# A change to a kernel

A Trainium2 kernel in raw Bass. Each change is traced through the code before it is run; then its result is given, and at the end why.

## The inputs

From the reference program:

~~~python
D_MODEL = 1024
BATCH = 1
SEQ = 512
DEPTH = 1
CTX_LEN = 256
GRID_W = 64
EPS = 1e-6
DN_HEADS = 8
DN_DK = 128
DN_DV = 128
DN_QK = DN_HEADS * DN_DK
DN_V = DN_HEADS * DN_DV
DN_CONV = 3
DN_CHUNK = 64
ATTN_HEADS = 8
ATTN_KV_HEADS = 2
ATTN_GROUP = ATTN_HEADS // ATTN_KV_HEADS
ATTN_DH = 128
ATTN_Q = ATTN_HEADS * ATTN_DH
ATTN_KV = ATTN_KV_HEADS * ATTN_DH
Q_BLOCK = 128
ROPE_THETA = 10000.0
ROPE_FREQS = ATTN_DH // 4
FFN_HIDDEN = 2816
FFN_RES_WEIGHT = 0.5
N_MOD = 9
IN_SIZES = (2 * DN_QK + DN_V, DN_V, 4 * DN_HEADS, ATTN_Q, 2 * ATTN_KV, 2 * D_MODEL)
IN_W = 2 * DN_QK + DN_V + DN_V + 4 * DN_HEADS + ATTN_Q + 2 * ATTN_KV + 2 * D_MODEL
kernel_name = 'hybrid_deltanet_gqa_macaron_prefix_block'
_drawn_inputs = setup_inputs
def setup_inputs(seed: int = 0) -> dict:
    key = jax.random.key(seed)
    ks = jax.random.split(key, 28)
    f32 = jnp.float32
    def nrm(i, shape, std):
        return std * jax.random.normal(ks[i], shape, f32)
    def gain(i, shape):
        return 1.0 + 0.1 * jax.random.normal(ks[i], shape, f32)
    dt = jnp.exp(jax.random.uniform(ks[15], (DEPTH, 2, DN_HEADS), f32, math.log(1e-3), math.log(1e-1)))
    return {
        'x': nrm(0, (BATCH, SEQ, D_MODEL), 1.0),
        'c': nrm(1, (BATCH, D_MODEL), 1.0),
        'ctx': nrm(2, (BATCH, CTX_LEN, D_MODEL), 1.0),
        'c_ctx': nrm(3, (D_MODEL,), 1.0),
        'w_mod': nrm(4, (DEPTH, D_MODEL, N_MOD * D_MODEL), 0.5 * D_MODEL ** -0.5),
        'b_mod': nrm(5, (DEPTH, N_MOD * D_MODEL), 0.01),
        'ffn1_pre': gain(6, (DEPTH, D_MODEL)),
        'ffn1_post': gain(7, (DEPTH, D_MODEL)),
        'ffn1_w_gu': nrm(8, (DEPTH, D_MODEL, 2 * FFN_HIDDEN), D_MODEL ** -0.5),
        'ffn1_w_down': nrm(9, (DEPTH, FFN_HIDDEN, D_MODEL), FFN_HIDDEN ** -0.5),
        'mix_pre': gain(10, (DEPTH, D_MODEL)),
        'mix_post': gain(11, (DEPTH, D_MODEL)),
        'w_in': nrm(12, (DEPTH, D_MODEL, IN_W), D_MODEL ** -0.5),
        'dn_conv': nrm(13, (DEPTH, DN_CONV, 2 * DN_QK + DN_V), DN_CONV ** -0.5),
        'dn_a_log': jnp.log(jax.random.uniform(ks[14], (DEPTH, 2, DN_HEADS), f32, 1.0, 16.0)),
        'dn_dt_bias': dt + jnp.log(-jnp.expm1(-dt)),
        'dn_out_norm': gain(16, (DEPTH, DN_DV)),
        'w_dn_out': nrm(17, (DEPTH, DN_V, D_MODEL), DN_V ** -0.5),
        'attn_q_norm': gain(18, (DEPTH, ATTN_DH)),
        'attn_k_norm': gain(19, (DEPTH, ATTN_DH)),
        'w_attn_out': nrm(20, (DEPTH, ATTN_Q, D_MODEL), ATTN_Q ** -0.5),
        'w_out': nrm(21, (DEPTH, D_MODEL, D_MODEL), D_MODEL ** -0.5),
        'ffn2_pre': gain(22, (DEPTH, D_MODEL)),
        'ffn2_post': gain(23, (DEPTH, D_MODEL)),
        'ffn2_w_gu': nrm(24, (DEPTH, D_MODEL, 2 * FFN_HIDDEN), D_MODEL ** -0.5),
        'ffn2_w_down': nrm(25, (DEPTH, FFN_HIDDEN, D_MODEL), FFN_HIDDEN ** -0.5),
    }
def setup_inputs(seed=0):
    import zlib
    import numpy as np
    out = dict(_drawn_inputs(seed))
    spreads = {}
    factors = {'b_mod': 3.823,
     'ffn1_post': 3.426,
     'attn_q_norm': 8.0,
     'attn_k_norm': 8.0,
     'ffn2_pre': 2.87,
     'ffn2_post': 3.91,
     'dn_out_norm': 3.493}
    for name, (base, spread) in spreads.items():
        noise = np.random.default_rng([zlib.crc32(name.encode()), seed]).standard_normal(out[name].shape)
        drawn = base * np.exp(spread * noise) if base else spread * noise
        out[name] = jnp.asarray(drawn.astype(out[name].dtype))
    for name, factor in factors.items():
        out[name] = (out[name] * factor).astype(out[name].dtype)
    return out
~~~

## The kernel

This version passes the check below. Parts that the changes do not touch are left out, as marked.

~~~python
import numpy as np
import concourse.bass as bass
from concourse import mybir
from concourse.alu_op_type import AluOpType as ALU
from contextlib import ExitStack
ACT = mybir.ActivationFunctionType
AX = mybir.AxisListType
F32 = mybir.dt.float32
F32R = mybir.dt.float32r
BF16 = mybir.dt.bfloat16
I32 = mybir.dt.int32
P = 128
D = 1024
KT = D // P
CTX, SEQ = 256, 512
T = CTX + SEQ
NC_CTX, NC_X = CTX // P, SEQ // P
NCH = NC_CTX + NC_X
EPS = 1e-6
H = 8
HKV = 2
DH = 128
HID = 2816 // P
# ... lines 24 to 29 left out
B_V = B_QKV + 1 + N_ITEM
B_DN = B_V + HKV
B_MERGE = B_DN + 4 * H
B_OUT = B_MERGE + 4 * KT
B_FFN2 = B_OUT + KT
NBLK = B_FFN2 + N_FFN
N_MOD = 72
N_MOD0 = 16
N_BOTH = 40
MOD_ITERS = {("up", 0): 4, ("down", 0): 2, ("up", 1): 4, ("down", 1): 2, ("up", 2): 2, ("down", 2): 0}
# ... lines 40 to 46 stand in the diff
V_C = V_DT + 1
NV = V_C + 2 * KT
G_CONV, G_BETA, G_GC, G_BEG, G_KD, G_DCY = 0, 9, 21, 33, 45, 57
NG = 69
class Blk:
    def __init__(self, base, it, j):
        at = base + j
        self.n = at + it * 4
        self.raw = at % RING
        self.pair = at % 2
        self.turn = at // 2 + it * 2
        self.load = at // RING + it
        self.base, self.it, self.j = base, it, j
    def ahead(self, d):
        return Blk(self.base, self.it, self.j + d)
def build(nc, W, WMOD, XT, VEC, CONV, CA, CB, OUT, XS, GR):
    ctx = ExitStack()
    with ctx:
        base0 = 16512
        def at(name, kb, shape, dt=F32):
            return nc.alloc_sbuf_tensor_at(name, [P] + shape, dt, offset=base0 + int(kb * 1024))
# ... lines 68 to 70 left out
        w_hi = at("w_hi", 16, [2, KT, P], F32R)
        w_lo = at("w_lo", 24, [2, KT, P], F32R)
        h_hi = at("h_hi", 32, [KT, T], F32R)
        h_lo = at("h_lo", 56, [KT, T], F32R)
        ca = at("ca", 80, [5, P])
        vec = at("vec", 82.5, [NV])
# ... lines 77 to 80 left out
        gall = at("gall", 85, [H, NG])
        cb = at("cb", 87.5, [14 * P + 2 * SEQ])
        w_mod = at("w_mod", 87.5, [2, KT, P])
        ident, ones, tri_le, tri_ge, swap = (ca[:, i, :] for i in range(5))
# ... lines 85 to 93 left out
        sg = at("sg", 196, [T])
# ... lines 95 to 127 left out
        bg = at("bg", 196, [NCH, 48])
        bgt = at("bgt", 197.25, [3, 96])
        o_dn = at("o_dn", 116, [H, SEQ])
        g_row = at("g_row", 94, [2, NCH, P])
        g_out = at("g_out", 198.5, [P])
        d_l = at("d_l", 132, [2, NCH, P])
        d_t = at("d_t", 138, [2, NCH, P])
        d_r = at("d_r", 144, [2, NCH, P])
# ... lines 136 to 142 stand in the diff
        d_qd = at("d_qd", 178, [2, NC_X, P])
        d_ktok = at("d_ktok", 182, [NCH, P])
        d_vtok = at("d_vtok", 185, [NCH, P])
        d_sq = at("d_sq", 182, [SEQ + T])
        d_c = at("d_c", 188, [3, T + 2])
# ... lines 148 to 156 stand in the diff
        oat_lo = at("oat_lo", 148, [H, SEQ], F32R)
        odn_hi = at("odn_hi", 164, [H, SEQ], F32R)
        odn_lo = at("odn_lo", 180, [H, SEQ], F32R)
        m_hi = at("m_hi", 100, [KT, SEQ], F32R)
        m_lo = at("m_lo", 116, [KT, SEQ], F32R)
# ... lines 162 to 168 left out
        ps = ctx.enter_context(nc.psum_tensor("ps", [P, 8, 512], F32))
        S = {}
        def s(name):
            if name not in S:
                S[name] = sem(name)
            return S[name]
        w_loaded = [s(f"w_loaded{i}") for i in range(RING)]
        wmod_loaded = [s(f"wmod_loaded{i}") for i in range(2)]
        psum_read = [s(f"psum_read{i}") for i in range(2)]
        SQ = {0: 0, 2: 1, 4: 2}
        segs_all = [(0, CTX, 0), (CTX, T, 1)]
        segs_x = [(CTX, T, 1)]
        def bank(blk, seg):
            b = 2 * blk.pair + seg
            return ps[:, b, 0:(CTX, SEQ)[seg]]
# ... lines 184 to 192 left out
        def all_read(eng, blocks):
            for p_ in range(2):
                eng.wait_ge(psum_read[p_], (blocks + 1 - p_) // 2 + 1)
# ... lines 196 to 205 left out
        def _(sp):
# ... lines 207 to 240 left out
        def _(g):
            g.sem_inc(psum_read[0], 1)
            g.sem_inc(psum_read[1], 1)
            g.sem_inc(s("g_ready"), 1)
            g.sem_inc(s("o_at"), 1)
            g.sem_inc(s("head_done"), 1)
# ... lines 247 to 262 left out
            def rows_load(h):
                g.dma_start(g_row[:].rearrange("p d c n -> p (d c n)"),
                            GR[bass.ds(h, 1)].rearrange("b r n -> b (r n)").to_broadcast([P, 2 * NCH * P])).then_inc(s("d_row"), 16)
# ... lines 266 to 280 left out
            g.wait_ge(s("cb_loaded"), 16)
            g.wait_ge(s("o_at"), H + 1)
            g.memset(d_up[:], 0.0).then_inc(s("d_up0"), 1)
            g.memset(zeros[:], 0.0)
            g.tensor_scalar(no_tri[:], tri2, -1.0, -30000.0, ALU.add, ALU.mult).then_inc(s("zeros"), 1)
# ... lines 286 to 297 stand in the diff
                g.wait_ge(s("t_set"), h * 3 + 3)
                level(1)
                level(2)
                for lv in range(3, LEVELS):
                    if lv == 3:
                        g.wait_ge(s("d_qk"), h * 2 + 2)
                    if lv in (3, 4):
                        d = lv - 3
                        g.wait_ge(s("d_qe"), h * 2 + (d + 1))
                        g.tensor_tensor(d_qd[:, d], d_qd[:, d],
                                        d_c[:, 0, CTX + 2:T + 2].rearrange("p (c n) -> p c n", c=NC_X),
                                        ALU.mult).then_inc(s("d_qd"), 1)
                    if lv == 5:
                        g.wait_ge(s("d_tokc"), h * 2 + 2)
                    if lv in (5, 6):
                        d = lv - 5
                        g.tensor_tensor(d_kd[:, d], d_ktok[:], bc(hc[:, G_KD + 6 * d:G_KD + 6 * d + 6]),
                                        ALU.mult).then_inc(s("d_kd"), 1)
# ... lines 316 to 318 left out
                g.tensor_tensor(d_l[:, 0], d_vtok[:], bc(hc[:, G_BETA:G_BETA + 6]), ALU.mult).then_inc(s("d_vb"), 1)
# ... lines 320 to 322 left out
            g.wait_ge(s("gemm_done"), B_OUT)
# ... lines 324 to 326 left out
        def _(a):
            zero, one, eps, eps_q = (small[:, i:i + 1] for i in range(4))
            def split(b):
                a.wait_ge(w_loaded[b.raw], (b.load + 1) * 16)
                a.activation(w_hi[:, b.pair], raw[:, b.raw], ACT.Copy).then_inc(s("w_hi"), 1)
            def step(b):
                a.wait_ge(s("gemm_done"), b.n + 1)
                if not (isinstance(b.n, int) and b.n + 2 >= NBLK):
                    split(b.ahead(2))
            def read_out(b, dst, seg_list, func=ACT.Copy):
                for lo, hi, sg_ in seg_list:
                    last = a.activation(dst(lo, hi), bank(b, sg_), func)
                last.then_inc(psum_read[b.pair], 1)
# ... lines 340 to 365 left out
            def pre_norm(r, p, lo):
# ... lines 367 to 372 left out
                for k in range(KT):
# ... lines 374 to 380 left out
                    for l, h_, sg_ in (segs_all if lo == 0 else segs_x):
                        last = a.activation(n_t2[:, k % 2, l:h_], n_t[:, k % 2, l:h_], ACT.Identity,
                                            bias=mod[:, 8 * mi + k, sg_:sg_ + 1], scale=drv[:, 2 * p, k, sg_:sg_ + 1])
# ... lines 384 to 429 left out
            def item_take(i):
# ... lines 431 to 433 left out
                for l, h_, sg_ in (segs_all if w == T else segs_x):
                    o_ = l - (T - w)
# ... lines 436 to 503 left out
            for j in range(HKV):
                a.wait_ge(s("at_vt"), j + 1)
                a.activation(a_v[:, :, j, :].rearrange("p (b c) n -> p b c n", b=2),
                             ps[:, 2 * j:2 * j + 2, 0:384].rearrange("p b (c n) -> p b c n", c=3), ACT.Copy).then_inc(s("at_vc"), 1)
# ... lines 508 to 513 left out
            def out_head(n):
                a.wait_ge(s("at_pv"), n + 1)
                a.activation(o_at[:, n, :], ps[:, 2 + n % 2, 0:SEQ], ACT.Copy).then_inc(s("o_at"), 1)
            for i in range(4 * H):
                t = i % 4
                a.wait_ge(s("at_max"), i + 1)
                a.activation(a_p[:, i % 2, :].rearrange("p (b n) -> p b n", b=2),
                             ps[:, 4 + 2 * (i % 2):6 + 2 * (i % 2), 0:384],
                             ACT.Exp, bias=a_m[:, 1, t:t + 1], scale=DH ** -0.5,
# ... lines 523 to 526 left out
                    out_head(i // 4 - 1)
            evac_pt(4 * H - 1)
            out_head(H - 1)
            def take(b):
                a.wait_ge(s("gemm_done"), b.n + 1)
# ... lines 532 to 538 stand in the diff
            def take_first(b):
                a.wait_ge(s("gemm_done"), b.n + 1)
# ... lines 541 to 575 stand in the diff
                a.wait_ge(s("gemm_done"), b[3].n + 1)
                a.activation(d_z[:], bank(b[3], 1), ACT.Silu).then_inc(psum_read[b[3].pair], 1)
                a.preload_act_table_set(LOG_SET)
                a.wait_ge(s("d_tok"), h * 2 + 1)
                a.activation(d_ktok[:, 0:3].rearrange("p c n -> p (c n)"), ps[:, 2, 0:384], ACT.Copy)
                a.activation(d_ktok[:, 3:6].rearrange("p c n -> p (c n)"), ps[:, 7, 0:384], ACT.Copy).then_inc(s("d_tokc"), 1)
                split(b[3].ahead(2))
                a.wait_ge(s("d_tok"), h * 2 + 2)
                a.activation(d_vtok[:].rearrange("p (b c) n -> p b (c n)", b=2), ps[:, 0:2, 0:384], ACT.Copy).then_inc(s("d_tokc"), 1)
                a.wait_ge(s("t_open"), h + 1)
                for gr in range(3):
                    a.wait_ge(s("t_set"), h * 3 + gr + 1)
                    a.activation(ps[:, TRB[gr], 0:2 * P], d_q[:, 1, 2 * gr:2 * gr + 2].rearrange("p c n -> p (c n)"),
# ... lines 589 to 633 stand in the diff
            def gate(blk, i):
                a.activation(m_s[:, i, :], bank(blk, 1), ACT.Sigmoid).then_inc(psum_read[blk.pair], 1)
            def merged(it):
                a.wait_ge(s("merged"), it + 1)
                a.activation(m_hi[:, bass.ds(it, 1), :].rearrange("p a n -> p (a n)"), m_b[:], ACT.Copy).then_inc(s("m_rounded"), 1)
# ... lines 639 to 641 left out
            step(Blk(B_MERGE, 0, 1))
            gate(Blk(B_MERGE, 0, 1), 1)
            a.wait_ge(s("head_done"), H + 1)
            for k in range(H):
                a.activation(odn_hi[:, k], o_dn[:, k], ACT.Copy).then_inc(s("o_rounded"), 1)
# ... lines 647 to 658 left out
            def out_proj(it):
                for j in range(4):
# ... lines 661 to 663 left out
                    a.activation((m_a, m_b)[j % 2][:], bank(blk, 1), ACT.Square).then_inc(s("ysq"), 1)
                    read_out(blk, lambda l, h_: cols(Y, Y2, 1, bass.ds(it * 4 + j, 1), l, h_), segs_x)
            a.wait_ge(s("gemm_done"), B_OUT)
# ... lines 667 to 677 left out
        def _(v):
            def split(b):
                v.wait_ge(s("w_hi"), b.n + 1)
                v.tensor_tensor(w_lo[:, b.pair], raw[:, b.raw], w_hi[:, b.pair].bitcast(F32), ALU.subtract)\
                 .then_inc(s("w_split"), 1)
            def step(b):
                if not (isinstance(b.n, int) and b.n + 2 >= NBLK):
                    split(b.ahead(2))
# ... lines 686 to 715 left out
            def mod_sums(u0, u1, bank_, c0=0):
                bias = vec[:, V_BMOD + u0:V_BMOD + u1].unsqueeze(2).to_broadcast([P, u1 - u0, 2 - c0])
# ... lines 718 to 736 left out
            def post_norm(r, p, lo):
                v.wait_ge(s("rstd"), r + 1)
                v.wait_ge(s("h_ready"), KT * (p + 1))
                def scaled(k):
                    if k >= 4:
                        v.wait_ge(s("x_new"), KT * p + k - 3)
                    v.tensor_tensor(n_y[:, k % 4, lo:T], cols(Y, Y2, p, k, lo, T), n_rs[:, lo:T], ALU.mult).then_inc(s("yn"), 1)
# ... lines 744 to 816 left out
            zero, one, eps, eps_q = (small[:, i:i + 1] for i in range(4))
# ... lines 818 to 833 left out
            def scaled(k):
                if k >= 2:
                    v.wait_ge(s("h_full"), k - 1)
                v.tensor_tensor(n_t[:, k % 2], X[:, k], n_rs[:], ALU.mult).then_inc(s("nrm_ready"), 1)
# ... lines 838 to 852 left out
            def item_norm(i):
# ... lines 854 to 857 left out
                o_ = CTX if i < HKV else 0
# ... lines 859 to 920 left out
            def gates_tables():
# ... lines 922 to 929 left out
                last.then_inc(s("gall"), 1)
# ... lines 931 to 961 left out
            for i in range(4 * H):
# ... lines 963 to 967 left out
                v.tensor_scalar(a_m[:, 1, t:t + 1], a_m[:, 0, t:t + 1], -DH ** -0.5, None, ALU.mult)\
# ... lines 969 to 972 left out
            def bc(x):
                return x.unsqueeze(2).to_broadcast([P, x.shape[1], P])
            v.wait_ge(s("gall"), 1)
            v.wait_ge(s("conv_loaded"), 16)
            v.wait_ge(s("d_up0"), 1)
            def split_attention(k0, k1):
# ... lines 979 to 1012 stand in the diff
                v.wait_ge(s("d_rstd"), h + 1)
# ... lines 1014 to 1019 stand in the diff
                v.wait_ge(s("d_eb1"), h + 1)
                v.sem_inc(s("d_halves"), 1)
                v.copy_predicated(d_t[:, 0], tri_le.bitcast(I32).unsqueeze(1).to_broadcast([P, NCH, P]), d_t[:, 1])\
                 .then_inc(s("d_pack"), 1)
                v.wait_ge(s("d_pack"), h + 1)
                v.wait_ge(s("d_kk"), h + 1)
                v.tensor_tensor(d_l[:, 0].rearrange("p (b c) n -> p b (c n)", b=2),
                                d_t[:, 0].rearrange("p (b c) n -> p b (c n)", b=2), ps[:, 4:6, 0:384], ALU.mult)\
                 .then_inc(s("d_l"), 1)
                v.wait_ge(s("d_l"), h + 1)
                for gr in range(3):
# ... lines 1031 to 1033 left out
                    v.wait_ge(s("t_off"), h * 3 + gr + 1)
                    v.tensor_tensor(x, x, ident.unsqueeze(1).to_broadcast([P, 2, P]), ALU.add).then_inc(s("t_set"), 1)
                def masked(i):
                    lv, gr = i // 3 + 1, i % 3
                    v.wait_ge(s("sv_t"), h * 21 + (i + 1))
                    v.tensor_tensor(d_w[:, gr], ps[:, TRB[gr], :].rearrange("p (c n) -> p c n", c=4),
                                    tri_mask[:, lv - 1, :].unsqueeze(1).to_broadcast([P, 4, P]), ALU.mult).then_inc(s("sv_w"), 1)
                def attn_mul(d):
                    v.wait_ge(s("d_kq"), h + 1)
                    v.wait_ge(s("d_e2"), h * 2 + (d + 1))
                    v.tensor_tensor(d_at[:, d].rearrange("p c n -> p (c n)"), d_r[:, d, 0:NC_X].rearrange("p c n -> p (c n)"),
# ... lines 1045 to 1112 stand in the diff
            def gated(blk, dst, i):
                gate = blk.ahead(-2)
                v.wait_ge(psum_read[gate.pair], gate.turn + 2)
                v.wait_ge(s("gemm_done"), blk.n + 1)
                v.tensor_tensor(dst[:], bank(blk, 1), m_s[:, i, :], ALU.mult).then_inc(psum_read[blk.pair], 1)
            def merged(it):
                v.wait_ge(psum_read[Blk(B_MERGE, it, 3).pair], Blk(B_MERGE, it, 3).turn + 2)
                v.tensor_tensor(m_b[:], m_a[:], m_b[:], ALU.add).then_inc(s("merged"), 1)
                v.wait_ge(s("m_rounded"), it + 1)
                v.tensor_tensor(m_lo[:, bass.ds(it, 1), :].rearrange("p a n -> p (a n)"), m_b[:],
                                m_hi[:, bass.ds(it, 1), :].rearrange("p a n -> p (a n)").bitcast(F32), ALU.subtract)\
# ... lines 1124 to 1126 left out
            for k in range(H):
                v.wait_ge(s("o_rounded"), H + k + 1)
                v.tensor_tensor(odn_lo[:, k], o_dn[:, k], odn_hi[:, k].bitcast(F32), ALU.subtract).then_inc(s("o_split"), 1)
# ... lines 1130 to 1143 left out
            def out_proj(it):
                for j in range(4):
                    step(Blk(B_OUT, it, j))
                    if not (isinstance(it, int) and it == KT // 4 - 1 and j == 3):
                        v.wait_ge(s("ysq"), it * 4 + (KT + j + 1))
                        v.wait_ge(s("ysq_used"), it * 4 + (8 + j + 2))
                        v.tensor_tensor(y_acc[:, CTX:T], y_acc[:, CTX:T], (m_a, m_b)[j % 2][:], ALU.add).then_inc(s("ysq_used"), 1)
# ... lines 1151 to 1158 left out
        def _(pe):
            def mm(out, lhsT, rhs, start=True, stop=True):
                return pe.matmul(out, lhsT, rhs, start=start, stop=stop)
            def add(out, lhsT, rhs):
                return pe.matmul(out, lhsT, rhs, start=False, stop=True, skip_group_check=True)
# ... lines 1164 to 1224 left out
            def ffn(i, b0, seg_list, mod_from=None):
                u0 = mod_from
                pairs = i * HID
                for kind, b, n, c, hid in ffn_parts(b0):
                    if kind == "up":
                        def body(it, b=b, u0=u0, c=c):
                            first = c == 0 and isinstance(it, int)
# ... lines 1232 to 1374 left out
            pe.wait_ge(s("o_at"), H + 1)
            def merge_gemm(it, j):
                hi, lo, off = ((h_hi, h_lo, 0), (h_hi, h_lo, 0), (oat_hi, oat_lo, CTX), (odn_hi, odn_lo, CTX))[j]
                gemm(Blk(B_MERGE, it, j), hi, lo, segs_x, off=off, ready=(s("o_split"), H * (j - 2)) if j >= 2 else None)
            def dn_gemm(h, j):
# ... lines 1380 to 1388 stand in the diff
                dn_gemm(h, 3)
                off = [c * P + (2 if c >= NC_CTX else 0) for c in range(NCH)]
                def tokens(i):
                    for c in range(NCH):
                        last = pe.transpose(ps[:, ((2, 7), (0, 1))[i][c // 3], P * (c % 3):P * (c % 3) + P],
                                             d_c[:, 1 + i, off[c]:off[c] + P], ident)
                    last.then_inc(s("d_tok"), 1)
                pe.wait_ge(s("d_qk"), h * 2 + 1)
                for c in range(NCH):
                    kc = d_c[:, 1, off[c]:off[c] + P]
                    last = mm(ps[:, 4 + c // 3, P * (c % 3):P * (c % 3) + P], kc, kc)
                last.then_inc(s("d_kk"), 1)
                pe.wait_ge(psum_read[b[2].pair], b[2].turn + 2)
# ... lines 1402 to 1407 left out
                pe.wait_ge(psum_read[b[3].pair], b[3].turn + 2)
                pe.wait_ge(s("d_silu"), h * 3 + 3)
                tokens(1)
                pe.wait_ge(s("d_l"), h + 1)
# ... lines 1412 to 1419 left out
                for gr in range(3):
                    tr = ps[:, TRB[gr], :]
                    pe.wait_ge(s("t_ps"), h * 3 + gr + 1)
# ... lines 1423 to 1426 left out
                def mid(i):
                    lv, gr = i // 3 + 1, i % 3
                    if i == 1 and not final:
                        pe.wait_ge(psum_read[nx.pair], nx.turn + 2)
# ... lines 1431 to 1436 left out
                def grow(i):
                    lv, gr = i // 3 + 1, i % 3
                    pe.wait_ge(s("sv_qc"), h * 18 + (i + 1))
                    for k in range(2):
                        q_, w_ = d_q[:, 0, 2 * gr + k], d_w[:, gr, k]
                        last = add(ps[:, TRB[gr], P * (2 + k):P * (3 + k)], w_, q_)
                        if lv < LEVELS - 1:
                            last = add(ps[:, TRB[gr], P * k:P * k + P], q_, w_)
                    last.then_inc(s("sv_t"), 1)
                for i in range(18):
                    mid(i)
# ... lines 1448 to 1513 stand in the diff
            for j in range(1, 4):
                merge_gemm(0, j)
            def merge(it):
                for j in range(4):
                    merge_gemm(it, j)
            with pe.Fori(1, KT, 1) as it:
                merge(it)
            def out_proj(it):
                for j in range(4):
                    gemm(Blk(B_OUT, it, j), m_hi, m_lo, segs_x, off=CTX, ready=(s("m_ready"), 0) if j == 0 else None)
# ... lines 1524 to 1528 left out
ORDER = [list(range(NCH)), list(range(NC_CTX))[::-1] + list(range(NC_CTX, NCH))[::-1]]
# ... lines 1530 to 1560 left out
def _ffn_blocks(w_gu, w_down):
    gu = _tiles(w_gu)
    out, hid = [], 0
    for n in FCH:
        pair = np.stack([gu[hid:hid + n], gu[HID + hid:HID + hid + n]], 1)
# ... lines 1566 to 1568 left out
def layout(i):
# ... lines 1570 to 1587 left out
    vec = np.concatenate([col(i[n][0]) for n in ("ffn1_pre", "ffn1_post", "mix_pre", "mix_post", "ffn2_pre", "ffn2_post",
                                                 "b_mod", "attn_q_norm", "attn_k_norm", "dn_out_norm")] + [gates, cc], 1)
    conv = i["dn_conv"][0].reshape(3, 3, H, P).transpose(3, 2, 1, 0).reshape(P, H, 9)
# ... lines 1591 to 1605 left out
~~~

## The check

Each version is built for the chip and then run in the instruction-level simulator with its race detector on. The run must end, and the outputs must be finite and agree with the reference within bounds. A version can fail by a data race, a semaphore race, a deadlock, NaN or inf, wrong values, a read of memory that it has not written, or a refusal by the build. The simulator fills memory that was never written with NaN and refuses most reads of bytes that still belong to an earlier tile.

## Change 1, to the kernel above

~~~diff
--- before.py
+++ after.py
@@ -40,7 +40,7 @@
 MOD0_PAIRS = 6
 LEVELS = 7
 LOG_SET, SILU_SET, SIGMOID_SET = "natural_log_exp_and_others", "silu_and_others", "sigmoid_and_others"
-TRB, UB, WB = (4, 5, 7), (0, 2, 4), (1, 3, 5)
+TRB = (4, 5, 7)
 V_PRE1, V_POST1, V_PREM, V_POSTM, V_PRE2, V_POST2 = range(0, 48, 8)
 V_BMOD = 48
 V_QN, V_KN, V_DN, V_ALOG, V_DT = range(V_BMOD + N_MOD, V_BMOD + N_MOD + 5)
@@ -136,7 +136,8 @@
         d_q = at("d_q", 150, [2, NCH, P])
         d_s = [at(f"d_s{i}", 156 + 3 * i, [NCH, P]) for i in range(2)]
         d_w = at("d_w", 162, [3, 4, P])
-        d_wc = at("d_wc", 162, [2, NCH, P])
+        d_vn = at("d_vn", 150, [2, 2, P])
+        d_os = at("d_os", 162, [SEQ])
         d_kd = at("d_kd", 168, [2, NCH, P])
         d_rs = at("d_rs", 168, [SEQ + T])
         d_at = at("d_at", 174, [2, NC_X, P])
@@ -148,9 +149,10 @@
         d_up = at("d_up", 197.125, [T + 4])
         d_z = at("d_z", 200.25, [SEQ])
         d_st = at("d_st", 202.25, [2, P])
-        d_vn = at("d_vn", 203.25, [2, P])
+        d_rhs = at("d_rhs", 203.25, [2, P])
         d_o = at("d_o", 204.25, [SEQ])
         hc = at("hc", 206.25, [NG])
+        hn = at("hn", 207.5, [NG])
         zeros = at("zeros", 206.75, [P], BF16)
         no_tri = at("no_tri", 207, [2, P], BF16)
         oat_hi = at("oat_hi", 132, [H, SEQ], F32R)
@@ -286,12 +288,12 @@
             def bc(x):
                 return x.unsqueeze(2).to_broadcast([P, x.shape[1], P])
             def head(h, final):
+                g.wait_ge(s("d_e1"), h * 2 + 2)
+                g.tensor_tensor(d_t[:, 1], d_t[:, 1], bc(hn[:, G_BETA + 6:G_BETA + 12]), ALU.mult).then_inc(s("d_eb1"), 1)
                 if not final:
                     g.wait_ge(s("d_diff"), h * 2 + 2)
                     g.wait_ge(s("d_qe"), h * 2 + 2)
                     rows_load(h + 1)
-                g.wait_ge(s("d_e1"), h * 2 + 2)
-                g.tensor_tensor(d_t[:, 1], d_t[:, 1], bc(hc[:, G_BETA + 6:G_BETA + 12]), ALU.mult).then_inc(s("d_eb1"), 1)
                 def level(lv):
                     g.tensor_tensor(d_s[lv % 2][:], d_l[:, 0], off_mask[:, lv, :].unsqueeze(1).to_broadcast([P, NCH, P]),
                                     ALU.mult).then_inc(s("lvl"), 1)
@@ -532,7 +534,6 @@
                 a.wait_ge(s("conv"), b.it * 3 + (4 if b.j == 5 else b.j))
                 a.activation(d_up[:, 1:CTX + 1], bank(b, 0), ACT.Copy)
                 a.activation(d_up[:, CTX + 3:T + 3], bank(b, 1), ACT.Copy).then_inc(psum_read[b.pair], 1)
-                split(b.ahead(2))
             def round_attention(k0, k1):
                 for k in range(k0, k1):
                     a.activation(oat_hi[:, k], o_at[:, k], ACT.Copy).then_inc(s("o_rounded"), 1)
@@ -541,35 +542,38 @@
                 a.wait_ge(s("conv"), b.it * 3 + 3)
                 a.activation(d_up[:, CTX + 3:T + 3], bank(b, 1), ACT.Copy).then_inc(psum_read[b.pair], 1)
                 split(b.ahead(2))
-            def decays(h):
-                for d in range(2):
-                    a.wait_ge(s("d_mn"), h * 4 + (2 * d + 1))
-                    a.activation(d_t[:, d], d_t[:, d], ACT.Exp).then_inc(s("d_e1"), 1)
-                    a.wait_ge(s("d_mn"), h * 4 + (2 * d + 2))
-                    a.activation(d_r[:, d, 0:NC_X], d_r[:, d, 0:NC_X], ACT.Exp, scale=-1.0).then_inc(s("d_e2"), 1)
-                    if d == 0:
-                        a.wait_ge(s("d_row"), h * 16 + 16)
-                    a.activation(d_qd[:, d], g_row[:, d, NC_CTX:], ACT.Exp).then_inc(s("d_qe"), 1)
-            def dn_head(h, final):
-                b = [Blk(B_DN, h, j) for j in range(4)]
+            def decay(h, d):
+                a.wait_ge(s("d_mn"), h * 4 + (2 * d + 1))
+                a.activation(d_t[:, d], d_t[:, d], ACT.Exp).then_inc(s("d_e1"), 1)
+            def decay_out(h, d):
+                a.wait_ge(s("d_mn"), h * 4 + (2 * d + 2))
+                a.activation(d_r[:, d, 0:NC_X], d_r[:, d, 0:NC_X], ACT.Exp, scale=-1.0).then_inc(s("d_e2"), 1)
+            def activate(h, ahead):
                 a.preload_act_table_set(SILU_SET)
+                a.wait_ge(s("conv"), h * 3 + 1)
                 a.activation(d_c[:, 0, CTX + 2:], d_c[:, 0, CTX + 2:], ACT.Silu).then_inc(s("d_silu"), 1)
                 a.wait_ge(s("d_silu"), h * 3 + 1)
                 a.activation(d_sq[:, 0:SEQ], d_c[:, 0, CTX + 2:], ACT.Square)
+                split(ahead)
                 a.wait_ge(s("conv"), h * 3 + 2)
                 a.activation(d_c[:, 1, :], d_c[:, 1, :], ACT.Silu).then_inc(s("d_silu"), 1)
                 a.wait_ge(s("d_silu"), h * 3 + 2)
                 a.activation(d_sq[:, SEQ:SEQ + CTX], d_c[:, 1, 0:CTX], ACT.Square)
                 a.activation(d_sq[:, SEQ + CTX:], d_c[:, 1, CTX + 2:], ACT.Square).then_inc(s("d_sq"), 1)
                 a.preload_act_table_set(LOG_SET)
+            def dn_head(h, final):
+                b = [Blk(B_DN, h, j) for j in range(4)]
                 take(b[2])
                 a.wait_ge(s("d_ss"), h + 1)
-                a.wait_ge(s("head_done"), h + 1)
                 a.activation(d_rs[:, 0:SEQ], ps[:, 4, :], ACT.Ln, bias=eps_q, scale=float(DH))
                 a.activation(d_rs[:, SEQ:SEQ + CTX], ps[:, 5, 0:CTX], ACT.Ln, bias=eps)
                 a.activation(d_rs[:, SEQ + CTX:], ps[:, 6, :], ACT.Ln, bias=eps).then_inc(s("d_ln"), 1)
                 a.wait_ge(s("d_ln"), h * 2 + 1)
                 a.activation(d_rs[:], d_rs[:], ACT.Exp, scale=-0.5).then_inc(s("d_rstd"), 1)
+                split(b[2].ahead(2))
+                a.wait_ge(s("d_row"), h * 16 + 16)
+                for d in range(2):
+                    a.activation(d_qd[:, d], g_row[:, d, NC_CTX:], ACT.Exp).then_inc(s("d_qe"), 1)
                 a.preload_act_table_set(SILU_SET)
                 a.wait_ge(s("conv"), h * 3 + 3)
                 a.activation(d_c[:, 2, :], d_c[:, 2, :], ACT.Silu).then_inc(s("d_silu"), 1)
@@ -589,45 +593,46 @@
                                  ACT.Copy).then_inc(s("t_ps"), 1)
                 if not final:
                     take_first(Blk(B_DN, h, 4))
-                def scaled(i):
-                    d, c = i // NCH, i % NCH
-                    if d < 2:
-                        x = a.activation(d_t[:, d, c], d_ktok[:, c], ACT.Identity, scale=hc[:, G_BEG + 6 * d + c:G_BEG + 6 * d + c + 1])
-                    else:
-                        x = a.activation(d_l[:, 1, c], d_vtok[:, c], ACT.Identity, scale=hc[:, G_BETA + 6 + c:G_BETA + 7 + c])
+                def scaled(c):
+                    x = a.activation(d_l[:, 1, c], d_vtok[:, c], ACT.Identity, scale=hc[:, G_BETA + 6 + c:G_BETA + 7 + c])
                     if c == NCH - 1:
-                        x.then_inc(s("d_kb" if d < 2 else "d_vb"), 1)
+                        x.then_inc(s("d_vb"), 1)
                 a.wait_ge(s("d_tokc"), h * 2 + 2)
                 for i in range(18):
                     a.wait_ge(s("sv_q"), h * 18 + (i + 1))
                     a.activation(d_q[:, 0, 2 * (i % 3):2 * (i % 3) + 2].rearrange("p c n -> p (c n)"), ps[:, 2 + i % 2, 0:2 * P],
                                  ACT.Copy).then_inc(s("sv_qc"), 1)
-                    scaled(i)
-                for gr in range(3):
-                    a.wait_ge(s("uw"), h * 3 + gr + 1)
-                    a.activation(d_q[:, :, 2 * gr:2 * gr + 2].rearrange("p d c n -> p d (c n)"),
-                                 ps[:, UB[gr], :].rearrange("p (d n) -> p d n", d=2), ACT.Copy).then_inc(s("u_c"), 1)
-                a.wait_ge(s("sc_o"), h * 8 + 8)
-                a.activation(d_o[:], ps[:, 3, :], ACT.Copy).then_inc(s("od_copy"), 1)
-                a.wait_ge(s("od_sum"), h + 1)
-                a.activation(d_sq[:, 0:SEQ], d_o[:], ACT.Square).then_inc(s("od_sq"), 1)
+                    if i < NCH:
+                        scaled(i)
+                    if not final and i in (6, 7, 12, 13):
+                        (decay if i % 2 == 0 else decay_out)(h + 1, (i - 6) // 6)
+                for t in range(NCH):
+                    for d in range(2):
+                        a.wait_ge(s("sc_t"), h * 12 + 2 * t + d + 1)
+                        a.activation(d_vn[:, d, t % 2], ps[:, 4 + d, P:2 * P], ACT.Copy, scale=-1.0 if t else 1.0).then_inc(s("sc_n"), 1)
                 if not final:
-                    decays(h + 1)
                     take(Blk(B_DN, h, 5))
+                a.wait_ge(s("od_copy"), h + 1)
+                a.activation(d_os[:], d_o[:], ACT.Square).then_inc(s("od_sq"), 1)
                 if final:
                     round_attention(0, 6)
                     step(Blk(B_MERGE, 0, 0))
+                else:
+                    activate(h + 1, Blk(B_DN, h, 7))
                 a.wait_ge(s("od_ss"), h + 1)
-                a.activation(d_rs[:, 0:SEQ], ps[:, 7, :], ACT.Ln, bias=eps, scale=1.0 / DH).then_inc(s("d_ln"), 1)
+                a.activation(d_os[:], ps[:, 7, :], ACT.Ln, bias=eps, scale=1.0 / DH).then_inc(s("d_ln"), 1)
                 a.wait_ge(s("d_ln"), h * 2 + 2)
-                a.activation(d_rs[:, 0:SEQ], d_rs[:, 0:SEQ], ACT.Exp, scale=-0.5).then_inc(s("od_rstd"), 1)
+                a.activation(d_os[:], d_os[:], ACT.Exp, scale=-0.5).then_inc(s("od_rstd"), 1)
             a.wait_ge(s("d_up0"), 1)
             first = [Blk(B_DN, 0, j) for j in range(2)]
             a.wait_ge(s("gemm_done"), first[0].n + 1)
             a.activation(d_up[:, CTX + 3:T + 3], bank(first[0], 1), ACT.Copy).then_inc(psum_read[first[0].pair], 1)
             split(first[0].ahead(2))
-            decays(0)
+            for d in range(2):
+                decay(0, d)
+                decay_out(0, d)
             take(first[1])
+            activate(0, first[1].ahead(2))
             with a.Fori(0, H - 1, 1) as h:
                 dn_head(h, False)
             dn_head(H - 1, True)
@@ -979,34 +984,41 @@
                 for k in range(k0, k1):
                     v.wait_ge(s("o_rounded"), k + 1)
                     v.tensor_tensor(oat_lo[:, k], o_at[:, k], oat_hi[:, k].bitcast(F32), ALU.subtract).then_inc(s("o_split"), 1)
+            def tables_next(h):
+                v.tensor_copy(hn[:], gall[:, bass.ds(h, 1), :].rearrange("p a n -> p (a n)")).then_inc(s("hc"), 1)
+                v.wait_ge(s("hc"), h * 2 + 1)
             def tables(h):
-                v.tensor_copy(hc[:], gall[:, bass.ds(h, 1), :].rearrange("p a n -> p (a n)")).then_inc(s("hc"), 1)
+                v.tensor_copy(hc[:], hn[:]).then_inc(s("hc"), 1)
+                v.wait_ge(s("hc"), h * 2 + 2)
             def conv(h, j, blk):
                 v.wait_ge(psum_read[blk.pair], blk.turn + 2)
-                if j == 0:
-                    step(blk)
+                for i in range(3):
+                    conv_tap(h, j, i)
+            def conv_tap(h, j, i):
                 lo = CTX + 2 if j == 0 else 0
                 n = T + 2 - lo
                 c = d_c[:, j, lo:]
-                tap = [hc[:, 3 * j + i:3 * j + i + 1] for i in range(3)]
-                v.tensor_scalar(c, d_up[:, lo:lo + n], tap[0], None, ALU.mult).then_inc(s("tap"), 1)
-                v.wait_ge(s("tap"), h * 6 + (2 * j + 1))
-                v.scalar_tensor_tensor(c, d_up[:, lo + 1:lo + 1 + n], tap[1], c, ALU.mult, ALU.add).then_inc(s("tap"), 1)
-                v.wait_ge(s("tap"), h * 6 + (2 * j + 2))
-                v.scalar_tensor_tensor(c, d_up[:, lo + 2:lo + 2 + n], tap[2], c, ALU.mult, ALU.add).then_inc(s("conv"), 1)
-                if j:
-                    step(blk)
-            def decays(h):
-                for d in range(2):
-                    if d == 0:
-                        v.wait_ge(s("d_row"), h * 16 + 16)
-                    v.tensor_tensor(d_q[:, d], hc[:, G_GC + 6 * d:G_GC + 6 * d + 6].unsqueeze(2).to_broadcast([P, NCH, P]),
-                                    g_row[:, d], ALU.subtract).then_inc(s("d_diff"), 1)
-                    v.wait_ge(s("d_diff"), h * 2 + (d + 1))
-                    v.tensor_scalar(d_t[:, d], d_q[:, d], 0.0, None, ALU.min).then_inc(s("d_mn"), 1)
-                    v.scalar_tensor_tensor(d_r[:, d, 0:NC_X], d_q[:, d, NC_CTX:], 0.0,
-                                           no_tri[:, d, :].unsqueeze(1).to_broadcast([P, NC_X, P]), ALU.max, ALU.add)\
-                     .then_inc(s("d_mn"), 1)
+                tap = hn[:, 3 * j + i:3 * j + i + 1]
+                if i == 0:
+                    v.tensor_scalar(c, d_up[:, lo:lo + n], tap, None, ALU.mult).then_inc(s("tap"), 1)
+                    return
+                v.wait_ge(s("tap"), h * 6 + (2 * j + i))
+                v.scalar_tensor_tensor(c, d_up[:, lo + i:lo + i + n], tap, c, ALU.mult, ALU.add)\
+                 .then_inc(s("tap" if i == 1 else "conv"), 1)
+            def decay_diff(h, d):
+                if d == 0:
+                    v.wait_ge(s("d_row"), h * 16 + 16)
+                else:
+                    v.wait_ge(s("d_mn"), h * 4 + 2)
+                v.tensor_tensor(d_q[:, 1], hn[:, G_GC + 6 * d:G_GC + 6 * d + 6].unsqueeze(2).to_broadcast([P, NCH, P]),
+                                g_row[:, d], ALU.subtract).then_inc(s("d_diff"), 1)
+            def decay_min(h, d):
+                v.wait_ge(s("d_diff"), h * 2 + (d + 1))
+                v.tensor_scalar(d_t[:, d], d_q[:, 1], 0.0, None, ALU.min).then_inc(s("d_mn"), 1)
+            def decay_max(d):
+                v.scalar_tensor_tensor(d_r[:, d, 0:NC_X], d_q[:, 1, NC_CTX:], 0.0,
+                                       no_tri[:, d, :].unsqueeze(1).to_broadcast([P, NC_X, P]), ALU.max, ALU.add)\
+                 .then_inc(s("d_mn"), 1)
             def dn_head(h, final):
                 b = [Blk(B_DN, h, j) for j in range(4)]
                 conv(h, 2, b[2])
@@ -1014,6 +1026,7 @@
                 v.tensor_tensor(d_c[:, 1, 0:CTX], d_c[:, 1, 0:CTX], d_rs[:, SEQ:SEQ + CTX], ALU.mult)
                 v.tensor_tensor(d_c[:, 1, CTX + 2:], d_c[:, 1, CTX + 2:], d_rs[:, SEQ + CTX:], ALU.mult).then_inc(s("d_qk"), 1)
                 v.tensor_tensor(d_c[:, 0, CTX + 2:], d_c[:, 0, CTX + 2:], d_rs[:, 0:SEQ], ALU.mult).then_inc(s("d_qk"), 1)
+                step(b[2])
                 v.wait_ge(s("d_e1"), h * 2 + 1)
                 v.tensor_tensor(d_t[:, 0], d_t[:, 0], bc(hc[:, G_BETA:G_BETA + 6]), ALU.mult).then_inc(s("d_eb0"), 1)
                 v.wait_ge(s("d_eb0"), h + 1)
@@ -1045,68 +1058,80 @@
                                     ps[:, 6, :], ALU.mult).then_inc(s("d_am"), 1)
                 attn_mul(0)
                 attn_mul(1)
+                if not final:
+                    tables_next(h + 1)
                 for i in range(18):
                     masked(i)
+                    if i == 7:
+                        step(b[3])
+                    if final:
+                        continue
+                    if i in (2, 9):
+                        decay_diff(h + 1, i // 9)
+                    if i in (4, 11):
+                        decay_min(h + 1, i // 11)
+                    if i in (5, 12):
+                        decay_max(i // 12)
                 for gr in range(3):
                     v.wait_ge(s("sv_t"), h * 21 + 18 + gr + 1)
-                    v.tensor_tensor(d_r[:, :, 2 * gr:2 * gr + 2],
+                    v.tensor_tensor(d_w[:, gr].rearrange("p (d c) n -> p d c n", d=2),
                                     ps[:, TRB[gr], 2 * P:].rearrange("p (c n) -> p c n", c=2).unsqueeze(1).to_broadcast([P, 2, 2, P]),
                                     tri2.unsqueeze(2).to_broadcast([P, 2, 2, P]), ALU.mult).then_inc(s("sv_r"), 1)
-                step(b[3])
-                def w_copy(gr):
-                    v.wait_ge(s("uw"), h * 3 + gr + 1)
-                    v.tensor_copy(d_wc[:, :, 2 * gr:2 * gr + 2].rearrange("p d c n -> p d (c n)"),
-                                  ps[:, WB[gr], :].rearrange("p (d n) -> p d n", d=2)).then_inc(s("w_c"), 1)
-                def new_values(t):
+                if not final:
+                    v.wait_ge(psum_read[Blk(B_DN, h, 4).pair], Blk(B_DN, h, 4).turn + 2)
+                    step(Blk(B_DN, h, 4))
+                    v.wait_ge(s("d_qd"), h * 2 + 2)
+                def residual(t):
                     for d in range(2):
-                        v.wait_ge(s("sc_w"), h * 10 + 2 * (t - 1) + d + 1)
-                        v.tensor_tensor(d_vn[:, d], d_q[:, d, ORDER[d][t]], ps[:, d, 0:P], ALU.subtract).then_inc(s("sc_v"), 1)
+                        c = ORDER[d][t]
+                        v.wait_ge(s("sc_x"), h * 10 + 2 * (t - 1) + d + 1)
+                        v.scalar_tensor_tensor(d_rhs[:, d], ps[:, 4 + d, 0:P], hc[:, G_BEG + 6 * d + c:G_BEG + 6 * d + c + 1],
+                                               d_l[:, d, c], ALU.mult, ALU.subtract).then_inc(s("sc_v"), 1)
                 def new_state(t):
                     for d in range(2):
                         c = ORDER[d][t]
                         v.wait_ge(s("sc_s"), h * 10 + 2 * t + d + 1)
                         if t == 0:
-                            v.tensor_copy(d_st[:, d], ps[:, 6 + d, 0:P]).then_inc(s("sc_st"), 1)
+                            v.tensor_copy(d_st[:, d], ps[:, 4 + d, 2 * P:3 * P]).then_inc(s("sc_st"), 1)
                         else:
                             v.scalar_tensor_tensor(d_st[:, d], d_st[:, d], hc[:, G_DCY + 6 * d + c:G_DCY + 6 * d + c + 1],
-                                                   ps[:, 6 + d, 0:P], ALU.mult, ALU.add).then_inc(s("sc_st"), 1)
-                w_copy(0)
-                w_copy(1)
-                new_state(0)
-                v.wait_ge(s("u_c"), h * 3 + 1)
-                new_values(1)
-                w_copy(2)
-                new_state(1)
-                v.wait_ge(s("u_c"), h * 3 + 3)
-                for t in range(2, NCH):
-                    new_values(t)
+                                                   ps[:, 4 + d, 2 * P:3 * P], ALU.mult, ALU.add).then_inc(s("sc_st"), 1)
+                v.wait_ge(s("d_vb"), h * 2 + 2)
+                for t in range(NCH):
+                    if t:
+                        residual(t)
                     if t < NCH - 1:
                         new_state(t)
+                    if t < 3 and not final:
+                        conv_tap(h + 1, 0, t)
                 if not final:
-                    v.wait_ge(s("sc_st"), h * 10 + 10)
+                    v.wait_ge(s("sc_v"), h * 10 + 10)
                     tables(h + 1)
-                    v.wait_ge(s("hc"), h + 2)
-                v.wait_ge(s("od_copy"), h + 1)
-                v.tensor_tensor(d_o[:], d_o[:], ps[:, 2, :], ALU.add).then_inc(s("od_sum"), 1)
+                v.wait_ge(s("sc_o"), h * 8 + 8)
+                v.tensor_copy(d_o[:], ps[:, 6, :]).then_inc(s("od_copy"), 1)
                 if not final:
-                    decays(h + 1)
-                    conv(h + 1, 0, Blk(B_DN, h, 4))
                     conv(h + 1, 1, Blk(B_DN, h, 5))
+                    step(Blk(B_DN, h, 5))
                 if final:
                     split_attention(0, 6)
                     step(Blk(B_MERGE, 0, 0))
                 v.wait_ge(s("od_rstd"), h + 1)
-                v.scalar_tensor_tensor(d_o[:], d_o[:], vec[:, V_DN:V_DN + 1], d_rs[:, 0:SEQ], ALU.mult, ALU.mult)\
+                v.scalar_tensor_tensor(d_o[:], d_o[:], vec[:, V_DN:V_DN + 1], d_os[:], ALU.mult, ALU.mult)\
                  .then_inc(s("od_v"), 1)
                 v.wait_ge(s("od_v"), h + 1)
                 v.tensor_tensor(o_dn[:, bass.ds(h, 1), :].rearrange("p a n -> p (a n)"), d_o[:], d_z[:], ALU.mult)\
                  .then_inc(s("head_done"), 1)
+            tables_next(0)
             tables(0)
             v.wait_ge(s("zeros"), 1)
-            v.wait_ge(s("hc"), 1)
-            decays(0)
+            step(Blk(B_DN, 0, 0))
+            for d in range(2):
+                decay_diff(0, d)
+                decay_min(0, d)
+                decay_max(d)
             conv(0, 0, Blk(B_DN, 0, 0))
             conv(0, 1, Blk(B_DN, 0, 1))
+            step(Blk(B_DN, 0, 1))
             with v.Fori(0, H - 1, 1) as h:
                 dn_head(h, False)
             dn_head(H - 1, True)
@@ -1380,9 +1405,7 @@
                 gemm(Blk(B_DN, h, j), h_hi, h_lo, segs_x if j in (0, 3, 4) else segs_all)
             def dn_head(h, final):
                 b = [Blk(B_DN, h, j) for j in range(4)]
-                dn_gemm(h, 2)
                 pe.wait_ge(s("d_sq"), h + 1)
-                pe.wait_ge(s("d_qe"), h * 2 + 2)
                 mm(ps[:, 4, :], ones, d_sq[:, 0:SEQ])
                 mm(ps[:, 5, 0:CTX], ones, d_sq[:, SEQ:SEQ + CTX])
                 mm(ps[:, 6, :], ones, d_sq[:, SEQ + CTX:]).then_inc(s("d_ss"), 1)
@@ -1448,66 +1471,86 @@
                     if i:
                         grow(i - 1)
                 grow(17)
-                pe.wait_ge(s("d_vb"), h * 2 + 2)
-                pe.wait_ge(s("d_kb"), h * 2 + 2)
-                pe.wait_ge(s("d_am"), h * 2 + 2)
-                def solved(gr):
-                    pe.wait_ge(s("sv_r"), h * 3 + gr + 1)
-                    for d in range(2):
-                        for k in range(2):
-                            c, o_ = 2 * gr + k, P * (2 * d + k)
-                            mm(ps[:, UB[gr], o_:o_ + P], d_r[:, d, c], d_l[:, d, c])
-                    for d in range(2):
-                        for k in range(2):
-                            c, o_ = 2 * gr + k, P * (2 * d + k)
-                            last = mm(ps[:, WB[gr], o_:o_ + P], d_t[:, d, c], d_r[:, d, c])
-                    last.then_inc(s("uw"), 1)
-                def from_state(t):
-                    for d in range(2):
-                        pe.wait_ge(s("sc_st"), h * 10 + 2 * (t - 1) + d + 1)
-                        mm(ps[:, d, 0:P], d_wc[:, d, ORDER[d][t]], d_st[:, d]).then_inc(s("sc_w"), 1)
+                next_key = [(k, i, sg) for k in range(KT) for i in range(3) for sg in segs_all]
+                next_value = list(next_key)
+                def piece(blk, parts, n):
+                    if final:
+                        return
+                    if len(parts) == 6 * KT:
+                        pe.wait_ge(s("w_split"), blk.n + 1)
+                        pe.wait_ge(psum_read[blk.pair], blk.turn + 1)
+                    for _ in range(n):
+                        k, i, (l, h_, sg_) = parts.pop(0)
+                        w, x = ((w_hi, h_hi), (w_hi, h_lo), (w_lo, h_hi))[i]
+                        last = mm(bank(blk, sg_), w[:, blk.pair, k, :], x[:, k, l:h_], k == 0 and i == 0, k == KT - 1 and i == 2)
+                    if not parts:
+                        last.then_inc(s("gemm_done"), 1)
+                def fill(n):
+                    piece(Blk(B_DN, h, 5), next_key, n)
+                def from_keys(t):
                     for d in range(2):
                         c = ORDER[d][t]
-                        if c >= NC_CTX:
-                            mm(ps[:, 2 + d, P * (c - NC_CTX):P * (c - NC_CTX) + P], d_st[:, d], d_qd[:, d, c - NC_CTX], True, False)
-                def from_values(t):
-                    vn = [d_vn[:, d] if t else d_q[:, d, ORDER[d][t]] for d in range(2)]
+                        pe.wait_ge(s("sc_st"), h * 10 + 2 * (t - 1) + d + 1)
+                        mm(ps[:, 4 + d, 0:P], d_c[:, 1, off[c]:off[c] + P], d_st[:, d]).then_inc(s("sc_x"), 1)
+                def solve(t):
                     for d in range(2):
+                        c = ORDER[d][t]
                         if t:
                             pe.wait_ge(s("sc_v"), h * 10 + 2 * (t - 1) + d + 1)
-                        if t < NCH - 1:
-                            mm(ps[:, 6 + d, 0:P], d_kd[:, d, ORDER[d][t]], vn[d]).then_inc(s("sc_s"), 1)
+                        mm(ps[:, 4 + d, P:2 * P], d_w[:, c // 2, 2 * d + c % 2], d_rhs[:, d] if t else d_l[:, d, c]).then_inc(s("sc_t"), 1)
+                def to_state(t):
                     for d in range(2):
-                        c = ORDER[d][t]
-                        if c >= NC_CTX:
-                            mm(ps[:, 2 + d, P * (c - NC_CTX):P * (c - NC_CTX) + P], vn[d], d_at[:, d, c - NC_CTX], False, True)\
-                                .then_inc(s("sc_o"), 1)
-                solved(0)
-                solved(1)
+                        pe.wait_ge(s("sc_n"), h * 12 + 2 * t + d + 1)
+                        mm(ps[:, 4 + d, 2 * P:3 * P], d_kd[:, d, ORDER[d][t]], d_vn[:, d, t % 2]).then_inc(s("sc_s"), 1)
+                def out_state(t):
+                    for d in range(2):
+                        o_ = P * (ORDER[d][t] - NC_CTX)
+                        pe.matmul(ps[:, 6, o_:o_ + P], d_st[:, d], d_qd[:, d, ORDER[d][t] - NC_CTX], start=t == NC_CTX and d == 0,
+                                  stop=True, skip_group_check=True)
+                def out_values(t):
+                    for d in range(2):
+                        o_ = P * (ORDER[d][t] - NC_CTX)
+                        pe.wait_ge(s("sc_n"), h * 12 + 2 * t + d + 1)
+                        add(ps[:, 6, o_:o_ + P], d_vn[:, d, t % 2], d_at[:, d, ORDER[d][t] - NC_CTX])\
+                            .then_inc(s("sc_o"), 1)
+                fill(12)
+                pe.wait_ge(s("d_vb"), h * 2 + 2)
+                pe.wait_ge(s("d_am"), h * 2 + 2)
+                pe.wait_ge(s("sv_r"), h * 3 + 2)
+                solve(0)
+                fill(3)
                 pe.wait_ge(s("d_kd"), h * 2 + 2)
-                pe.wait_ge(s("u_c"), h * 3 + 1)
                 pe.wait_ge(s("sv_r"), h * 3 + 3)
-                from_values(0)
-                solved(2)
-                pe.wait_ge(s("w_c"), h * 3 + 1)
-                from_state(1)
-                from_values(1)
-                pe.wait_ge(s("w_c"), h * 3 + 3)
-                pe.wait_ge(s("u_c"), h * 3 + 3)
-                pe.wait_ge(s("d_qd"), h * 2 + 2)
-                for t in range(2, NCH):
-                    from_state(t)
-                    from_values(t)
-                if not final:
-                    dn_gemm(h, 5)
+                to_state(0)
+                fill(3)
+                for t in range(1, NCH):
+                    from_keys(t)
+                    if t > NC_CTX:
+                        out_values(t - 1)
+                    else:
+                        fill(3)
+                    solve(t)
+                    if t == NC_CTX:
+                        pe.wait_ge(s("d_qd"), h * 2 + 2)
+                    if t >= NC_CTX:
+                        out_state(t)
+                    else:
+                        fill(3)
+                    if t < NCH - 1:
+                        to_state(t)
+                    fill(3 if t < NCH - 3 else 5)
+                out_values(NCH - 1)
                 if final:
-                    pe.wait_ge(s("od_copy"), h + 1)
                     merge_gemm(0, 0)
+                piece(Blk(B_DN, h, 6), next_value, 3 * KT)
                 pe.wait_ge(s("od_sq"), h + 1)
-                mm(ps[:, 7, :], ones, d_sq[:, 0:SEQ]).then_inc(s("od_ss"), 1)
+                mm(ps[:, 7, :], ones, d_os[:]).then_inc(s("od_ss"), 1)
+                piece(Blk(B_DN, h, 6), next_value, 3 * KT)
+                pe.wait_ge(s("od_copy"), h + 1)
             pe.wait_ge(s("zeros"), 1)
             dn_gemm(0, 0)
             dn_gemm(0, 1)
+            dn_gemm(0, 2)
             with pe.Fori(0, H - 1, 1) as h:
                 dn_head(h, False)
             dn_head(H - 1, True)
~~~

### Trace

1. The hunks, in order.
- `UB`, `WB` go; `TRB` stays.
- `d_wc` goes. `d_vn` becomes [2,2,P] at 150; new `d_os` at 162, `d_rhs` at 203.25, `hn` at 207.5.
- GpSimd multiplies `d_t[:, 1]` by `hn`, before `rows_load`.
- `take` loses its split; `decays` divides into `decay` and `decay_out`; `activate` runs one head early; the `head_done` wait goes.
- ScalarE drops `d_kb` and `u_c`, interleaves the next decays and copies `d_vn`.
- VectorE gains `tables_next`, `conv_tap`, `residual`; its solved inverses go into `d_w`.
- PE drops the U/W products, uses banks 4 and 5 for the scan and bank 6 for the output, and spreads blocks 5 and 6 as `piece`s.

2. Space. `hn` ends at 16512 + 212480 + 276 = 229268 bytes, under 229376. `no_tri` ends at 207.5 and `hc` at about 206.52, so `hn` overlaps neither. `d_rhs` fills 203.25 to 204.25, right up to `d_o`.

3. Overlays. `d_vn` (150–152) lies on `d_q[:, 0]` (150–153). Its first write waits `sc_t`, issued after `grow(17)`; the Trainium skill states that matmuls complete in program order, so those reads are over. `d_q[:, 1]` starts at 153 and is clear. `d_os` (162–164) lies on `d_w` group 0. ScalarE writes it after `od_copy`, which VectorE issues after `sc_o` reaches 8h+8, past every `solve`. The next `masked` write of `d_w` follows VectorE's own `od_v` wait.

4. `hn`. `tables_next(0)` takes `hc` to 1 and `tables(0)` to 2; in head h the waits are 2(h+1)+1 and 2(h+1)+2, which match. Can `tables_next(h + 1)` overwrite `hn` under GpSimd? `v.wait_ge(s("d_eb1"), h + 1)` comes earlier in head h. GpSimd's next read waits `d_e1`, which follows `d_mn` and hence the new table. `hc` is overwritten after `sc_v` 10h+10; `d_vb` (2 per head, one from ScalarE and one from GpSimd) was waited first, and `d_kd` reached VectorE through PE's `sc_s`.

5. Next decays inside the solve. `decay_diff` at i=2 overwrites `d_q[:, 1]` after `masked(2)` waited `sv_t` 21h+3, so the transposes of the three groups are done. The body of `mid` is partly left out. Later, d=1 at i=9 waits `d_mn` 4(h+1)+2, meaning both uses of d=0 are over. ScalarE at i=6 needs the minimum issued by VectorE at i=4; `masked(4)` needs `grow(1)`, hence only two `sv_qc`. At i=12 the minimum is at i=11, needing nine. No cycle. `d_row` for h+1 comes after `d_qe` 2h+2, now early in head h and independent of that head's GpSimd work beyond `d_eb1`. `d_r[:, d]` is overwritten after `attn_mul` on the same engine, and its old solve use is gone.

6. Fill counts. The list has 8·3·2 = 48 entries. Fills: 12+3+3 = 18; t=1 gives 9 (27); t=2 gives 3+3 (33); t=3, 4, 5 give 5 each, total 48. So `gemm_done` for block 5 fires once, before `take(Blk(B_DN, h, 5))` is needed. Block 6 is 24+24. In `final` both return at once.

7. Splits. Block 5: ScalarE `split(b[3].ahead(2))`, VectorE `step(b[3])` at i=7, PE waits `w_split`. Block 6: `take_first` and `step(Blk(B_DN, h, 4))`. Block 7: inside `activate`, after `conv` 3(h+1)+1; VectorE's `step(Blk(B_DN, h, 5))` comes after it has produced the later `conv`, so neither waits on the other in a ring. Block 4: after `d_rstd` and after `d_qk`. At the start, `step(Blk(B_DN, 0, 0))` needs only block 0's take. All blocks still split in order.

8. Banks 0–3. Tokens(1) sits in 0,1, so block 5's pair is 0. Could PE overwrite tokens before ScalarE copies them? ScalarE waits `d_tokc` 2h+2 before its `sv_qc` increments, and PE waits those in `grow`. Block 6 in banks 2,3 waits block 4's `psum_read` and follows all `sv_qc`. Closed.

9. Banks 4,5 in the scan. t=0: `solve` waits `sv_r` 3h+2, freeing groups 0 and 1. ScalarE reads after `sc_t`; `to_state` waits `sc_n`; VectorE reads after `sc_s`; `from_keys(1)` waits `sc_st` per d; `residual` waits `sc_x`; `solve(1)` waits `sc_v` per d. Each bank changes hands under a wait. At t=5 there is no `to_state`; the next head's `d_ss` matmuls follow waits on `sc_v` and `sc_n`. Totals per head: `sc_x`, `sc_v`, `sc_s`, `sc_st` 10, `sc_t` and `sc_n` 12, `sc_o` 8, as the strides say.

10. Bank 6. The Trainium skill says that `start` clears bits over the whole bank, and that a later write without it overwrites where clear. Only t=2, d=0 (columns 0) starts. d=1 has c=5, columns 384, clear, overwritten. t=3 takes 128 and 256, clear. From t=4 the bits are set and the sums add both directions. No second `start` loses a sum. `d_am` guards the earlier reader and the closing `od_copy` wait the later one.

11. Buffers in the scan. `d_vn` slot t%2: `out_values(t - 1)` precedes `solve(t)`, so slot t−2 is read. `d_st`: `out_state(t)` precedes `to_state(t)`, and `new_state(t)` waits `sc_s`. `d_c[:, 1]` is now read by `from_keys(5)`; `conv(h + 1, 1)` follows `sc_o` 8h+8. `d_c[:, 0]` is rewritten after `d_qd` 2h+2, with `d_kq` behind `attn_mul`.

12. Arithmetic. Rhs = beg·(K S) − beta·v, solved by the same inverse and negated for t>0; t=0 solves beta·v with scale 1. That equals U − W S. `d_w` index 2d + c%2 matches its `(d c)` layout. `residual` has one PSUM input, which is legal.

13. The dropped `head_done` wait. `d_rs` is no longer read at the head's end. Does `d_z` lose its guard? ScalarE rewrites it after `conv` 3h+3, which VectorE issues after the prior head's last read. `d_sq` over `d_ktok`/`d_vtok` follows `od_copy`, after `d_vb` and `d_kd`.

14. Last head. `merge_gemm(0, 0)` uses bank 3, free after `sv_qc`; `round_attention` over `d_l`, `d_t` follows `od_copy`.

15. No fault stands. The riskiest new access is the early write to `d_q[:, 1]`, closed by `masked(2)`'s `sv_t` wait, with residual doubt in unprinted `mid` lines. The forecast is a pass.

Verdict before the run: it passes the check (chance of passing: 82 in 100).

### Result

The version passed the check. It also gave the right result on a Trainium2 chip.

## Why change 1 passed

A near version failed with a data race:

~~~text
RaceCondition: Single-core race (core 0)
WRITE(d_q_116) without proper synchronization with prior op READ(d_q_116) which is DVE instruction #1123, but this WRITE is only synchronized with DVE instructions through #1121.
Prior Instruction I-4311 : DVE TensorScalarPtr out=[dt.float32@d_r_115_set:[[1536, 128], [1, 512]]] in=[dt.float32@d_q_116_set+1024:[[1536, 128], [1, 512]], 0, dt.bfloat16@no_tri_138_set:[[256, 128], [0, 4], [1, 128]]] op0=AluOpType.max reverse0=False op1=AluOpType.add reverse1=False apply_transpose=False is_tensor_scalar_addr=False is_scalar_tensor_tensor=True is_tensor_tensor_scan=False negate_second_output=False  update:S[d_mn]++1
[cut]
~~~

From that version to this one:

~~~diff
--- before.py
+++ after.py
@@ -613,6 +613,6 @@
                 if not final:
                     take(Blk(B_DN, h, 5))
-                a.wait_ge(s("sc_o"), h * 8 + 8)
-                a.activation(d_os[:], ps[:, 6, :], ACT.Square).then_inc(s("od_sq"), 1)
+                a.wait_ge(s("od_copy"), h + 1)
+                a.activation(d_os[:], d_o[:], ACT.Square).then_inc(s("od_sq"), 1)
                 if final:
                     round_attention(0, 6)
@@ -1009,4 +1009,6 @@
                 if d == 0:
                     v.wait_ge(s("d_row"), h * 16 + 16)
+                else:
+                    v.wait_ge(s("d_mn"), h * 4 + 2)
                 v.tensor_tensor(d_q[:, 1], hn[:, G_GC + 6 * d:G_GC + 6 * d + 6].unsqueeze(2).to_broadcast([P, NCH, P]),
                                 g_row[:, d], ALU.subtract).then_inc(s("d_diff"), 1)
@@ -1504,5 +1506,5 @@
                     for d in range(2):
                         o_ = P * (ORDER[d][t] - NC_CTX)
-                        pe.matmul(ps[:, 6, o_:o_ + P], d_st[:, d], d_qd[:, d, ORDER[d][t] - NC_CTX], start=t < NC_CTX + 2,
+                        pe.matmul(ps[:, 6, o_:o_ + P], d_st[:, d], d_qd[:, d, ORDER[d][t] - NC_CTX], start=t == NC_CTX and d == 0,
                                   stop=True, skip_group_check=True)
                 def out_values(t):
~~~

The place most easily broken is the reuse of `d_q[:, 1]` as one scratch area for both directions. `decay_diff(h, 0)` fills it, `decay_min` and `decay_max(0)` read it, and `decay_diff(h, 1)` overwrites it. The line that keeps it right is `v.wait_ge(s("d_mn"), h * 4 + 2)`: both d=0 reads increment `d_mn`, so the overwrite waits for both.

The near version lacked that wait. Its message names the read: a `max`/`add` instruction out of `d_q` at +1024, which is 768 (second half) plus 256 (chunk `NC_CTX`), into the start of `d_r`. That is `decay_max(0)`. The writer is cut from the message; likely it is the d=1 `decay_diff` in the prologue, where the calls are adjacent. "DVE instructions through #1121" fits the `d_diff` wait in `decay_min`, with the read at #1123. The message gives the rule: issue order on the Vector queue does not order a write after an earlier read.

Two other places differ. The square now reads `d_o` after `od_copy`, so ScalarE no longer reads bank 6 beside VectorE's copy. `start` is now set once, so no later start clears bits of partial sums in bank 6; the Trainium skill's PSUM page gives both rules. Neither earlier form's failure was run separately.

The trace in hindsight. Step 5 decided it: the d=1 wait at `d_mn` 4(h+1)+2 covers both d=0 uses. It was traced only inside the loop; the adjacent prologue calls use the same line with h = 0, value 2.

Step 11 is false in "`out_values(t - 1)` precedes `solve(t)`": that call needs `t > NC_CTX`, so it holds only for t = 3, 4, 5. At t=2, slot 0 was last read by `to_state(0)`.

Step 5's "overwritten after `attn_mul` on the same engine" is true but not enough under the message's rule; the `hc` wait in `tables_next` closes it.

Step 15 singled out the d=0 write, while the near run broke, likely, at d=1. Its doubt about unprinted `mid` lines is settled for this check by the simulator pass. The correct chip result was reported separately.

To carry over. When a change folds two per-direction buffers into one scratch area, check that a wait or an explicit drain before the second fill covers every read of the first, even on the same Vector queue, and check the back-to-back prologue calls as well as the loop.
